# Gated block: chunked delta-rule recurrence, attention, merge and output projection

A Trainium2 kernel in Tile, and a series of changes to it. Each change is traced through the code, then its result is given.

`run_plan` walks a list of products. For each one it loads weights in chunks, splits them into a rounded high part and a remainder (`wh`, `wl`), and accumulates on TensorE into `acc` tiles, for most products of a two-slot PSUM pool. The generators in `side` (`normalise`, `group_decay`, `duo_front`) and `back` (`group_back`, `start_att`, `gate`, `attend`, `turn_merged`) are advanced by `pump`, so their instructions fall in the code between the chunks of the products. `duo_front` builds the operands of the recurrence for two tiles of a group. `group_back` solves the triangular systems through the DRAM tiles `nb` and `rb`, then steps four chunks of 64 tokens. Tracked reads and writes of each tile give the semaphore waits; pool tags with few slots, and the `queue` edges, decide what else must wait.

## The inputs

The reference program's inputs, by name, type and shape:

~~~text
x: float32 [1, 256, 2048]
pre_norm_g: float32 [1, 2048]
post_norm_g: float32 [1, 2048]
w_in: float32 [1, 2048, 12288]
mu_rkv: float32 [1, 3, 1024]
mu_wa: float32 [1, 2, 2048]
w0: float32 [1, 1024]
w1: float32 [1, 2048, 64]
w2: float32 [1, 64, 1024]
a0: float32 [1, 1024]
a1: float32 [1, 2048, 64]
a2: float32 [1, 64, 1024]
k_k: float32 [1, 1024]
k_a: float32 [1, 1024]
r_k: float32 [1, 16, 64]
ln_x_g: float32 [1, 1024]
ln_x_b: float32 [1, 1024]
rel_bias: float32 [1, 16, 513]
w_branch_rwkv: float32 [1, 1024, 2048]
w_branch_attn: float32 [1, 1024, 2048]
b_merge: float32 [1, 2, 2048]
w_out: float32 [1, 2048, 2048]
~~~

## The kernel

This version passes the check below. Parts that the changes do not touch are left out, as marked.

~~~python
from collections import deque
from contextlib import ExitStack
import concourse.bass as bass
import concourse.tile as tile
from concourse import mybir
from concourse.masks import make_identity
from concourse._compat import with_exitstack
F32 = mybir.dt.float32
F32R = mybir.dt.float32r
AF = mybir.ActivationFunctionType
ALU = mybir.AluOpType
AX = mybir.AxisListType
PSUM = bass.MemoryType.PSUM
DRAM = bass.MemoryType.DRAM
QF = 2
QB = 2
BQ = 2
BD = 1
NR = 3
NH = 4
NL = 4
ZI = 6
NWARM = 11
FIRST = ((0, 1), (1, 1), (2, 2))
ORDER = "q0 r2 v0 z0 v1 r6 r0 z2 q2 r4 q4 q6 z4 z6"
P = 128
D = 2048
DB = 1024
T = 256
C = 64
KT = D // P
KB = DB // P
DECAY = 0.606531
NORM_EPS = 1e-6
GN_EPS = 64e-5
V_PRE, V_MUW, V_MUA = 0, 16, 32
V_MUR, V_MUK, V_MUV = 48, 56, 64
V_A0, V_KK, V_KA, V_RK, V_LG, V_LB = 72, 80, 88, 96, 104, 112
NV = 120
H_A0, H_KA = 0, 8
O_R, O_K, O_V, O_ZR, O_Q, O_KA, O_VA, O_ZA, O_MR, O_MA = (
    0, 1024, 2048, 3072, 4096, 5120, 6144, 7168, 8192, 10240)
@with_exitstack
def kernel_body(ctx: ExitStack, tc, x, xt, vecs, w_in, wa1, w2, a2, w0, rel, w_br, w_ba, w_out, post_g, bm, out):
    nc = tc.nc
    PE, ACT, DVE, POOL = nc.tensor, nc.scalar, nc.vector, nc.gpsimd
    cp = ctx.enter_context(tc.tile_pool(name="cp", bufs=1))
    st = ctx.enter_context(tc.tile_pool(name="st", bufs=3))
    bg = ctx.enter_context(tc.tile_pool(name="bg", bufs=1))
    tp = ctx.enter_context(tc.tile_pool(name="tp", bufs=2))
    pm = ctx.enter_context(tc.tile_pool(name="pm", bufs=2, space=PSUM))
    ps = ctx.enter_context(tc.tile_pool(name="ps", bufs=4, space=PSUM))
    dr = ctx.enter_context(tc.tile_pool(name="dr", bufs=2, space=DRAM))
    def small(name):
        return ps.tile([P, 512], F32, tag="sm", name=name)
    def col(t, o):
        return t[:, o:o + 1]
    ahead = {}
    def queue(ins, go=True):
        e = ins.ins.engine
        if go and e in ahead:
            tc.add_manual_dep(ins.ins, ahead[e].name, mybir.DependencyInfo(
                mybir.DependencyClass.NoSync, mybir.DependencyReason.DATA), reason="queue")
        if go:
            ahead[e] = ins.ins
    def split(h, l, src, go=False):
        queue(ACT.activation(h, src, AF.Copy), go)
        queue(DVE.tensor_tensor(l, src, h.bitcast(F32), op=ALU.subtract), go)
    def w_tile(nm):
        return st.tile([P, 4, 256], F32, tag="raw", name=f"raw_{nm}", bufs=NR)
    def w_load(src, k0, c0, nm):
        t = w_tile(nm)
        nc.sync.dma_start(t, src[k0 * P:(k0 + 4) * P, c0:c0 + 256].rearrange("(k p) c -> p k c", p=P))
        return t
    def wide_chunks(src, c0, nm):
        def load(g):
            t = w_tile(f"{nm}{g}")
            nc.sync.dma_start(t.rearrange("p k c -> p (k c)").rearrange("p (k c) -> p k c", k=2),
                              src[g * 256:(g + 1) * 256, c0:c0 + 512].rearrange("(k p) c -> p k c", p=P))
            return t
        return [lambda g=g: load(g) for g in range(src.shape[0] // 256)]
    def chunks(src, ktiles, c0, nm):
        return [lambda g=g: w_load(src, g * 4, c0, f"{nm}{g}") for g in range(ktiles // 4)]
    vt = cp.tile([P, NV], F32, name="vt")
    nc.scalar.dma_start(vt, vecs)
    raw8 = bg.tile([P, 8, 4, 256], F32, tag="hth", name="raw8")
    hn = []
    hr = [bg.tile([P, n, 2, T], F32R, tag=t, name=f"hr_{t}") for t, n in (("A", 8), ("yrl", 4), ("yrh", 4))]
    xT = [bg.tile([P, 8, T], F32, tag=t, name=f"xT_{t}") for t in ("UV", "R")]
    xs2 = bg.tile([P, 4, T], F32, tag="bon", name="xs2")
    warm = cp.tile([P, 2], F32, name="warm")
    DVE.memset(warm, 1.0)
    ACT.activation(warm[:, 0:1], warm[:, 1:2], AF.Sqrt)
    wo = tp.tile([P, P], F32, tag="kk", name="wo")
    DVE.memset(wo, 1.0)
    wp = small("wp")
    for n in range(NWARM):
        PE.matmul(wp[:, 0:P], wo, wo, start=True, stop=True)
    def h_raw(k):
        t = hr[0][:, k] if k < 8 else hr[1 + (k - 8) // 4][:, k % 4]
        return t[:, 0, :], t[:, 1, :]
    def h_norm(k):
        return hn[0][:, k]
    def first_raw(g):
        def f(wh, wl):
            xg = xT[g // 2][:, (g % 2) * 4:(g % 2) * 4 + 4, :]
            raw = raw8[:, 2 * g]
            for k, n in FIRST if g == 0 else ((0, 4),):
                rows = slice((4 * g + k) * P, (4 * g + k + n) * P)
                queue(nc.sync.dma_start(xg[:, k:k + n, :], xt[rows, :].rearrange("(k p) t -> p k t", p=P)))
                queue((nc.sync if g else nc.scalar).dma_start(raw[:, k:k + n, :], w_in[rows, O_K:O_K + 256].rearrange("(k p) c -> p k c", p=P)))
            for k, n in FIRST if g == 0 else ((0, 4),):
                for i in range(k, k + n):
                    kk = 4 * g + i
                    hk = h_raw(kk)
                    queue(ACT.activation(hk[0], xg[:, i, :], AF.Copy, scale=col(vt, V_PRE + kk)), not g)
                    queue(DVE.scalar_tensor_tensor(hk[1], xg[:, i, :], col(vt, V_PRE + kk), hk[0].bitcast(F32),
                                                   op0=ALU.mult, op1=ALU.subtract), not g)
                split(wh[:, k:k + n, :], wl[:, k:k + n, :], raw[:, k:k + n, :], not g)
        f.whole = True
        return f
    def second_raw(g):
        def f(wh, wl):
            raw = raw8[:, 2 * g + 1]
            queue(nc.sync.dma_start(raw, w_in[g * 512:(g + 1) * 512, O_R:O_R + 256].rearrange("(k p) c -> p k c", p=P)))
            split(wh, wl, raw, not g)
            xg = xT[g // 2][:, (g % 2) * 4:(g % 2) * 4 + 4, :]
            if g == 0:
                queue(ACT.activation(xs2, xg, AF.Square))
            else:
                sq = bg.tile([P, 4, T], F32, tag=("v", "s", "v")[g - 1], name=f"xsq{g}")
                ACT.activation(sq, xg, AF.Square)
                DVE.tensor_tensor(xs2, xs2, sq, op=ALU.add)
        f.whole = True
        return f
    ident = cp.tile([P, P], F32, name="ident")
    make_identity(nc, ident)
    rones = tp.tile([P, 2, T], F32, tag="zs", name="rones", bufs=1)
    ones = rones[:, 1, 0:P]
    POOL.memset(ones, 1.0)
    onesb = cp.tile([P, P], F32, name="onesb")
# ... lines 142 to 144 left out
    onesr = cp.tile([P, P], F32R, name="onesr")
    DVE.tensor_copy(onesr, onesb)
    cen = cp.tile([P, P], F32, name="cen")
    DVE.scalar_tensor_tensor(cen, onesb, -1.0 / 64.0, ident, op0=ALU.mult, op1=ALU.add)
    eps = cp.tile([P, 3], F32, name="eps")
# ... lines 150 to 152 left out
    cum = cp.tile([P, 2, 65], F32, name="cum")
# ... lines 154 to 160 left out
    msk = cp.tile([P, 2, C], F32, name="msk")
    mtmp = tp.tile([P, 2, C], F32, tag="ta", name="mtmp")
# ... lines 163 to 166 left out
    m16 = cp.tile([P, C], F32, name="m16")
    POOL.memset(m16, 0.0)
    mt2 = tp.tile([P, C], F32, tag="ta", name="mt2")
# ... lines 170 to 177 left out
    om = cp.tile([P, 24], F32, name="om")
    DVE.tensor_scalar(om, vt[:, V_MUR:V_MUR + 24], -1.0, 1.0, op0=ALU.mult, op1=ALU.add)
    hv = cp.tile([P, 16], F32, name="hv")
    for o, v in ((H_A0, V_A0), (H_KA, V_KA)):
        DVE.tensor_scalar_mul(hv[:, o:o + 8], vt[:, v:v + 8], 0.5)
    side, back = deque(), deque()
    def step(d, n):
        while n > 0 and d:
            try:
                next(d[0])
                n -= 1
            except StopIteration:
                d.popleft()
    def pump(n):
        nonlocal turn
        turn += 1
        step(side, n)
        if turn % BD == 0:
            step(back, BQ)
    def drain():
        step(side, 10 ** 9)
        step(back, 10 ** 9)
    turn = 0
    plan = []
    def product(nm, raws, act, token_major, done=None, quota=1, before=None, wide=False, first=False):
        plan.append(dict(nm=nm, raws=raws, act=act, tm=token_major, done=done, quota=quota, before=before, wide=wide, first=first))
    def project(nm, c0, done, token_major=False, quota=1, **kw):
        product(nm, chunks(w_in, KT, c0, nm), kw.pop("act", h_norm), token_major, done, quota, **kw)
    def matmuls(acc, q, m, kk, k, wh, wl, first, last):
        a = q["act"](kk)
        ms = slice(m * P, (m + 1) * P)
# ... lines 209 to 222 left out
    def run_plan():
        steps = [(q, g) for g in range(4) for q in plan[:2]] + [(q, g) for q in plan[2:] for g in range(len(q["raws"]))]
        parts = {}
        def prepare(n):
            q, g = steps[n]
            if q is plan[-1] and g == len(q["raws"]) - 1:
                wh = bg.tile([P, 4, 256], F32R, tag="v", name="wh_last")
                wl = bg.tile([P, 4, 256], F32R, tag="bon", name="wl_last")
            else:
                wh, wl = (st.tile([P, 4, 256], F32R, tag=t, name=f"{t}_{q['nm']}{g}", bufs=n) for t, n in (("wh", NH), ("wl", NL)))
# ... lines 233 to 239 left out
        for n, (q, g) in enumerate(steps):
# ... lines 241 to 243 left out
            if g == 0:
# ... lines 245 to 248 left out
                else:
                    q["acc"] = pm.tile([P, 2, 512], F32, tag="mm", name=f"acc_{q['nm']}")
# ... lines 251 to 291 left out
    def norm_factor():
        DVE.tensor_tensor(xs2[:, 0:2, :], xs2[:, 0:2, :], xs2[:, 2:4, :], op=ALU.add)
        DVE.tensor_tensor(xs2[:, 0, :], xs2[:, 0, :], xs2[:, 1, :], op=ALU.add)
        pb = small("rb")
        PE.matmul(pb[:, :T], ones, xs2[:, 0, :], start=True, stop=True)
        ACT.activation(rbc, pb[:, :T], AF.Sqrt, scale=1.0 / D, bias=eps[:, 0:1])
        DVE.reciprocal(rbc, rbc)
    def normalise():
        hn.append(bg.tile([P, KT, 2, T], F32R, tag="hth", name="hn"))
        for g in range(4):
            xg = xT[g // 2][:, (g % 2) * 4:(g % 2) * 4 + 4, :]
            hg = hn[0][:, 4 * g:4 * g + 4]
            for i in range(4):
                DVE.scalar_tensor_tensor(xg[:, i, :], xg[:, i, :], col(vt, V_PRE + 4 * g + i), rbc, op0=ALU.mult, op1=ALU.mult)
            split(hg[:, :, 0, :], hg[:, :, 1, :], xg)
            yield
        RA.append(bg.tile([P, 2 * DB], F32, tag="R", name="RA"))
        nc.sync.dma_start(RA[0][64:128, DB:2 * DB], a2)
        POOL.memset(RA[0][0:64, DB:2 * DB], 0.0)
    def take(out, acc, raw=False):
        if raw:
            DVE.tensor_tensor(out, acc[:, :, 0:256], rb2, op=ALU.mult)
        else:
            ACT.activation(out, acc[:, :, 256:512], AF.Copy)
            DVE.tensor_tensor(out, acc[:, :, 0:256], out, op=ALU.add)
    w2e = bg.tile([65, DB], F32, tag="w2", name="w2e")
    RA = []
    zw = cp.tile([65, T], F32, name="zw")
    za = cp.tile([P, T], F32, name="za")
    POOL.memset(za[0:64, :], 0.0)
    POOL.memset(zw[64:65, :], 1.0)
    lab = []
    def lora_weights(q):
        if not q:
            ab = bg.tile([P, 8, 256], F32, tag="AB1", name="lab0")
            lab.extend((ab[:, 0:4], ab[:, 4:8]))
        else:
            lab.extend(bg.tile([P, 4, 256], F32, tag=t, name=f"lab_{t}") for t in ("Y", "s"))
        for g in (2 * q, 2 * q + 1):
            queue(nc.sync.dma_start(lab[g][:, :, 0:128], wa1[g * 512:(g + 1) * 512, :].rearrange("(k p) c -> p k c", p=P)))
    def lora_raw(g):
        def f(wh, wl):
            ab = lab[g]
            for n, o in ((0, V_MUW), (1, V_MUA)):
                mu = vt[:, o + 4 * g:o + 4 * g + 4].unsqueeze(2).to_broadcast([P, 4, 64])
                DVE.tensor_tensor(ab[:, :, 128 + 64 * n:192 + 64 * n], ab[:, :, 64 * n:64 * n + 64], mu, op=ALU.mult)
            split(wh, wl, ab)
        f.whole = True
        return f
    def lora_done(acc):
        sh = tp.tile([P, 2, T + 1], F32, tag="xs", name="lsh", bufs=2)
        POOL.memset(sh[:, :, 0:1], 0.0)
        take(sh[:, :, 1:T + 1], acc, True)
        t = tp.tile([P, T], F32, tag="ta", name="lz")
        DVE.tensor_tensor(t, sh[:, 0, 1:T + 1], sh[:, 1, 1:T + 1], op=ALU.subtract)
        DVE.tensor_tensor(t[0:64], t[0:64], sh[0:64, 1, 0:T], op=ALU.add)
        DVE.tensor_tensor(za[64:128], t[64:128], sh[64:128, 1, 0:T], op=ALU.add)
        ACT.activation(zw[0:64, :], t[0:64], AF.Tanh)
    yrt = []
    def yr(j):
        return yrt[0][:, j] if j < 4 else yrt[j // 2 - 1][:, j % 2]
    G = [None, None]
    HS = (slice(0, 64), slice(64, 128))
    SB = cp.tile([P, 4, 2, C], F32, name="SB")
    POOL.memset(SB, 0.0)
    def group_new(g):
        d = {}
        d["AB"] = [bg.tile([P, 2, 4, 4, C], F32, tag=(("AB0", "AB1"), ("yrl", "yrh"))[g][q], name=f"AB{g}{q}") for q in range(2)]
        d["v"] = bg.tile([P, 4, T], F32, tag="v", name=f"v{g}")
        d["bon"] = bg.tile([P, 4, T], F32, tag="bon", name=f"bon{g}")
        d["f"] = bg.tile([P, 4, 4], F32, tag="f", name=f"f{g}", bufs=2)
        d["s"] = bg.tile([P, 2, 512], F32, tag="s", name=f"s{g}")
        d["k"], d["r"] = {}, {}
        return d
    def group_decay(g):
        d = G[g]
        for i in range(2):
            p = small(f"lw{g}{i}")
            PE.matmul(p, zw[0:65, i * P:(i + 1) * P], w2e[0:65, g * 512:(g + 1) * 512], start=True, stop=True)
            ACT.activation(d["s"][:, i, :], p, AF.Tanh, scale=0.5)
            DVE.tensor_scalar(d["s"][:, i, :], d["s"][:, i, :], 0.5, 0.5, op0=ALU.mult, op1=ALU.add)
            yield
    def head_sums(sq, nm):
        hi, lo = (tp.tile([P, 2, T], F32R, tag="ta", name=f"{nm}{n}") for n in "hl")
        split(hi, lo, sq)
        p = small(nm)
        for n, t in enumerate((hi, lo)):
            PE.matmul(p, onesr, t.rearrange("p m t -> p (m t)"), start=n == 0, stop=n == 1)
        return p
    def duo_front(j0):
        g = j0 // 4
        d = G[g]
        q0 = j0 % 4
        qs = slice(q0, q0 + 2)
        k, r = d["k"][q0], d["r"][q0]
        if "A" not in d:
            d["A"] = bg.tile([P, 2, 4, 4, 2, C], F32, tag="A", name=f"A{g}")
            d["UV"] = bg.tile([P, 2, 4, 4, C], F32, tag="UV", name=f"UV{g}")
            for h in range(2):
                POOL.memset(d["UV"][HS[h], h], 0.0)
        AB, A, v, UV = d["AB"][q0 // 2], d["A"], d["v"], d["UV"]
        def ab(n, hs=slice(0, P)):
            return AB[hs, :, :, n, :].rearrange("p j c t -> p (j c) t")
        def ch(t, hs=slice(0, P)):
            return t[hs].rearrange("p j (c t) -> p (j c) t", c=4)
        sq = tp.tile([P, 2, T], F32, tag="kk", name=f"sq{j0}")
        for m in range(2):
            ACT.activation(sq[:, m, :], k[:, m, :], AF.Square, scale=col(vt, V_KK + j0 + m))
        pn = head_sums(sq, f"pn{j0}")
        rn = tp.tile([P, 2, T], F32, tag="rn", name=f"rn{j0}", bufs=1)
        ACT.activation(rn.rearrange("p m t -> p (m t)"), pn, AF.Sqrt)
        yield
        pp = tp.tile([P, 8, 65], F32, tag="pp", name=f"pp{j0}")
        iv = tp.tile([P, 8, C], F32, tag="iv", name=f"iv{j0}", bufs=1)
        ta = tp.tile([P, 2, T], F32, tag="ta", name=f"ta{j0}")
        for m in range(2):
            pc = small(f"pc{j0}{m}")
            for i in range(2):
                PE.matmul(pc[:, i * 130:(i + 1) * 130], d["s"][:, i, (q0 + m) * P:(q0 + m + 1) * P],
                          cum.rearrange("p c t -> p (c t)"), start=True, stop=True)
            pcv = pc[:, 0:260].rearrange("p (c t) -> p c t", c=4)
            ACT.activation(pp[:, 4 * m:4 * m + 4, :], pcv, AF.Exp, scale=-DECAY)
            ACT.activation(iv[:, 4 * m:4 * m + 4, :], pcv[:, :, 1:65], AF.Exp, scale=DECAY)
            pa = small(f"pa{j0}{m}")
            PE.matmul(pa[:, :T], RA[0][:, DB + (j0 + m) * P:DB + (j0 + m + 1) * P], za, start=True, stop=True)
# ... lines 417 to 422 left out
        fr = tp.tile([P, 8], F32, tag="fr", name=f"fr{j0}")
# ... lines 424 to 429 left out
        kk = tp.tile([P, 2, T], F32, tag="kk", name=f"kk{j0}")
        for m in range(2):
            DVE.scalar_tensor_tensor(kk[:, m, :], k[:, m, :], col(vt, V_KK + j0 + m), rn[:, m, :], op0=ALU.mult, op1=ALU.mult)
        DVE.scalar_tensor_tensor(ab(0), ch(kk), -1.0, pp[:, :, 0:64], op0=ALU.mult, op1=ALU.mult)
        yield
        DVE.scalar_tensor_tensor(kk, ta, 1.0, kk, op0=ALU.add, op1=ALU.mult)
        for h in range(2):
            DVE.scalar_tensor_tensor(ab(2 + h, HS[h]), ch(kk, HS[h]), 0.5, iv[HS[h]], op0=ALU.mult, op1=ALU.mult)
        yield
        for m in range(2):
            DVE.tensor_scalar(ta[:, m, :], ta[:, m, :], 1.0, col(hv, H_KA + j0 + m), op0=ALU.subtract, op1=ALU.mult)
        DVE.scalar_tensor_tensor(k, ta, 1.0, k, op0=ALU.add, op1=ALU.mult)
        for h in range(2):
            DVE.tensor_tensor(ab(3 - h, HS[h]), ch(k, HS[h]), iv[HS[h]], op=ALU.mult)
        yield
        for m in range(2):
            DVE.scalar_tensor_tensor(r[:, m, :], r[:, m, :], col(vt, V_RK + j0 + m), k[:, m, :], op0=ALU.mult, op1=ALU.mult)
        pb = head_sums(r, f"pb{j0}")
        DVE.tensor_tensor(d["bon"][:, qs, :], pb.rearrange("p (m t) -> p m t", m=2), v[:, qs, :], op=ALU.mult)
        yield
        for m in range(2):
            jj = q0 + m
            pv = small(f"pv{j0}{m}")
            for c in range(4):
                for h in range(2):
                    PE.matmul(pv[HS[1 - h], c * C:(c + 1) * C], v[:, jj, c * C:(c + 1) * C], cen[:, HS[h]], start=True, stop=True)
            ACT.activation(UV[64:128, 0, jj].rearrange("p c v -> p (c v)"), pv[64:128, 0:256], AF.Copy)
            ACT.activation(UV[0:64, 1, jj].rearrange("p c v -> p (c v)"), pv[0:64, 0:256], AF.Copy)
            yield
            pA = [small(f"pA{j0}{m}{h}") for h in range(2)]
# ... lines 460 to 466 left out
            yield
        if q0:
            back.append(group_back(g))
            if g:
                back.append(start_att())
    def group_back(g):
        d = G[g]
        AB, A, UV = d["AB"], d["A"], d["UV"]
        Au = A.rearrange("p h j c a t -> p h (j c) a t")
        nb = dr.tile([2, 4, 16, 16, 16], F32, tag="nb", name=f"nb{g}")
        rb = dr.tile([2, 4, 16, 16, 16], F32, tag="rb", name=f"rb{g}")
        for h in range(2):
            for b in range(4):
                p0 = 64 * h + 16 * b
                nc.sync.dma_start(nb[h, b].rearrange("u i j -> i u j"), Au[p0:p0 + 16, h, :, 0, 16 * b:16 * b + 16])
        N = tp.tile([P, 16, 16], F32, tag="Z2", name=f"N{g}", bufs=3)
        nc.sync.dma_start(N.rearrange("p i j -> p (i j)"), nb.rearrange("h b u i j -> (h b u) (i j)"))
        S = tp.tile([P, 16, 16], F32, tag="Z2", name=f"S{g}", bufs=3)
        pr = tp.tile([P, 256], F32, tag="kk", name=f"pr{g}")
        POOL.memset(S, 0.0)
        POOL.memset(S.rearrange("p i j -> p (i j)")[:, 0:256:17], 1.0)
        R = RA[0][:, 0:DB].rearrange("p (u t) -> p u t", u=16)
# ... lines 489 to 495 left out
            DVE.tensor_reduce(S[:, i, i + 1:16], pv, axis=AX.X, op=ALU.add)
            if i % 5 == 0:
                yield
        nc.sync.dma_start(rb.rearrange("h b u i j -> (h b u) (i j)"), S.rearrange("p i j -> p (i j)"))
        for h in range(2):
            for b in range(4):
                p0 = 64 * h + 16 * b
                nc.sync.dma_start(R[p0:p0 + 16, :, 16 * b:16 * b + 16], rb[h, b].rearrange("u i j -> i u j"))
        yield
        Rq = [R[:, q * 8:q * 8 + 8, :] for q in range(2)]
        A2, B2 = [slice(64 * h, 64 * h + 32) for h in range(2)], [slice(64 * h + 32, 64 * h + 64) for h in range(2)]
        p1, p2, p3, p4, Zt, Z2 = ([None, None] for _ in range(6))
        for q in range(2):
            Tj = tp.tile([P, 8, C], F32, tag="pp", name=f"T{g}{q}")
            DVE.transpose(Tj.rearrange("p u t -> p (u t)"), Rq[q].rearrange("p u t -> p (u t)"))
            p1[q] = small(f"z{g}{q}")
            for u in range(8):
                for h in range(2):
                    PE.matmul(p1[q][HS[h], u * C:(u + 1) * C], Au[HS[h], h, q * 8 + u, 0, :], Tj[HS[h], u, :], start=True, stop=True)
        yield
        for q in range(2):
            Zt[q] = tp.tile([P, 8, C], F32, tag="W", name=f"Z{g}{q}", bufs=2)
            DVE.tensor_tensor(Zt[q], p1[q].rearrange("p (u t) -> p u t", u=8), m16.unsqueeze(1).to_broadcast([P, 8, C]), op=ALU.mult)
            p2[q] = small(f"xx{g}{q}")
            for u in range(8):
                for h in range(2):
                    PE.matmul(p2[q][HS[h], u * C:(u + 1) * C], Zt[q][HS[h], u, :], Rq[q][HS[h], u, :], start=True, stop=True)
        yield
        for q in range(2):
            DVE.tensor_tensor(Rq[q], p2[q].rearrange("p (u t) -> p u t", u=8), Rq[q], op=ALU.add)
            T2 = tp.tile([P, 8, 32], F32, tag="Z2", name=f"T2{g}{q}", bufs=3)
            DVE.transpose(T2, Rq[q][:, :, 0:32])
            p3[q] = small(f"z2{g}{q}")
            for u in range(8):
                for h in range(2):
                    PE.matmul(p3[q][B2[h], u * 32:(u + 1) * 32], Au[A2[h], h, q * 8 + u, 0, 32:64], T2[A2[h], u, :], start=True, stop=True)
        yield
        for q in range(2):
            Z2 = tp.tile([P, 8, 32], F32, tag="Z2", name=f"Z2{g}{q}", bufs=3)
            ACT.activation(Z2[32:64].rearrange("p u t -> p (u t)"), p3[q][32:64, 0:256], AF.Copy)
            DVE.tensor_copy(Z2[96:128].rearrange("p u t -> p (u t)"), p3[q][96:128, 0:256])
            p4[q] = small(f"x2{g}{q}")
            for u in range(8):
                for h in range(2):
                    PE.matmul(p4[q][A2[h], u * 32:(u + 1) * 32], Z2[B2[h], u, :], Rq[q][B2[h], u, 32:64], start=True, stop=True)
        yield
        for q in range(2):
            ACT.activation(Rq[q][0:32, :, 32:64], p4[q][0:32, 0:256].rearrange("p (u t) -> p u t", u=8), AF.Copy)
            DVE.tensor_copy(Rq[q][64:96, :, 32:64], p4[q][64:96, 0:256].rearrange("p (u t) -> p u t", u=8))
        yield
        BTs = []
        for c in range(3):
            BTs.append(tp.tile([P, 4, P], F32, tag="BT", name=f"BT{g}{c}", bufs=3))
            pt = small(f"pt{g}{c}")
            for jj in range(4):
                PE.transpose(pt[:, jj * P:(jj + 1) * P], AB[jj // 2][:, jj % 2, c, 2:4, :].rearrange("p a t -> p (a t)"), ident)
            ACT.activation(BTs[c].rearrange("p j t -> p (j t)"), pt, AF.Copy)
        yield
        Y = bg.tile([P, 4, 4, C], F32, tag=("Y", "v")[g], name=f"Y{g}")
        d["Y"] = Y
        for c in range(4):
            pw = small(f"pw{g}{c}")
            for jj in range(4):
                for h in range(2):
                    PE.matmul(pw[HS[h], jj * C:(jj + 1) * C], A[:, h, jj, c, 0, :], UV[:, h, jj, c, :], start=jj == 0, stop=jj == 3 and not c)
            for jj in range(4):
                for h in range(2):
                    if c:
                        PE.matmul(pw[HS[h], jj * C:(jj + 1) * C], AB[jj // 2][:, jj % 2, c, 0, :], SB[:, jj, h, :], start=False, stop=jj == 3)
            W = tp.tile([P, 4, C], F32, tag="W", name=f"W{g}{c}", bufs=2)
            ACT.activation(W.rearrange("p j t -> p (j t)"), pw[:, 0:256], AF.Copy)
            pu = small(f"pu{g}{c}")
            for jj in range(4):
                for h in range(2):
                    PE.matmul(pu[HS[h], jj * C:(jj + 1) * C], R[HS[h], jj * 4 + c, :], W[HS[h], jj, :], start=True, stop=True)
            puv = pu[:, 0:256].rearrange("p (j t) -> p j t", j=4)
            DVE.tensor_copy(UV[HS[0], 0, :, c], puv[HS[0]])
            ACT.activation(UV[HS[1], 1, :, c], puv[HS[1]], AF.Copy)
            yield
            py = small(f"py{g}{c}")
            for jj in range(4):
                for h in range(2):
                    if c:
                        PE.matmul(py[HS[h], jj * C:(jj + 1) * C], SB[:, jj, h, :], AB[jj // 2][:, jj % 2, c, 1, :], start=jj == 0, stop=False)
            if c < 3:
                pg = small(f"pg{g}{c}")
# ... lines 582 to 584 left out
            for jj in range(4):
                for h in range(2):
                    PE.matmul(py[HS[h], jj * C:(jj + 1) * C], UV[:, h, jj, c, :], A[:, h, jj, c, 1, :], start=jj == 0 and not c, stop=jj == 3)
            if c < 3:
                pgv = pg[:, 0:256].rearrange("p (j t) -> p j t", j=4)
                for h in range(2):
                    fb = d["f"][HS[h], :, c].unsqueeze(2).to_broadcast([C, 4, C])
                    src = pgv[HS[h]]
                    sh = SB[HS[h], :, h, :]
                    if c:
                        DVE.tensor_tensor(sh, src, sh, op=ALU.add)
                        src = sh
                    DVE.tensor_tensor(sh, src, fb, op=ALU.mult)
            ACT.activation(Y[:, :, c, :], py[:, 0:256].rearrange("p (j t) -> p j t", j=4), AF.Copy)
            yield
        Yf = Y.rearrange("p j c t -> p j (c t)")
        for q in range(2):
            sq = tp.tile([P, 2, T], F32, tag="kk", name=f"ysq{g}{q}")
            ACT.activation(sq, Yf[:, 2 * q:2 * q + 2, :], AF.Square, scale=0.125)
            pvr = small(f"pvr{g}{q}")
            for m in range(2):
                PE.matmul(pvr[:, m * T:(m + 1) * T], onesb, sq[:, m, :], start=True, stop=True)
            rs = tp.tile([P, 2, T], F32, tag="pp", name=f"rs{g}{q}")
            ACT.activation(rs.rearrange("p m t -> p (m t)"), pvr, AF.Sqrt, bias=eps[:, 1:2])
# ... lines 609 to 621 left out
    def rkv(j0, what):
        g = j0 // 4
        d = G[g]
        q0 = j0 % 4
        def done(acc):
            nmk = "rkv"[what]
            xs = tp.tile([P, 2, T + 1], F32, tag="xs", name=f"xs{nmk}{j0}", bufs=2)
            POOL.memset(xs[:, :, 0:1], 0.0)
            take(xs[:, :, 1:T + 1], acc, j0 == 0 or (j0, what) == (2, 1))
            if what == 2:
                dst = d["v"][:, q0:q0 + 2, :]
            else:
                dst = tp.tile([P, 2, T], F32, tag=nmk, name=f"{nmk}{j0}")
                d[nmk][q0] = dst
            for m in range(2):
                j = j0 + m
                ACT.activation(dst[:, m, :], xs[:, m, 1:T + 1], AF.Copy, scale=col(om, 8 * what + j))
                DVE.scalar_tensor_tensor(dst[:, m, :], xs[:, m, 0:T], col(vt, V_MUR + 8 * what + j), dst[:, m, :], op0=ALU.mult, op1=ALU.add)
            if what == 2:
                side.append(duo_front(j0))
        return done
    kept = []
    def r0_done(acc):
        norm_factor()
        side.append(normalise())
        G[0] = group_new(0)
        nc.sync.dma_start(w2e[0:64, :], w2)
        nc.sync.dma_start(w2e[64:65, :], w0)
        rkv(0, 1)(kept[0])
        rkv(0, 0)(acc)
    product("k0", [first_raw(q) for q in range(4)], h_raw, False, kept.append, first=True)
    product("r0", [second_raw(q) for q in range(4)], h_raw, False, r0_done, first=True)
    def v0_raw(g):
        def f():
            t = w_tile(f"v0{g}")
            queue(nc.sync.dma_start(t, w_in[g * 512:(g + 1) * 512, O_V:O_V + 256].rearrange("(k p) c -> p k c", p=P)))
            if g in (1, 2):
                lora_weights(g - 1)
            return t
        return f
    product("v0", [v0_raw(g) for g in range(4)], h_raw, False, lambda acc: rkv(0, 2)(acc), quota=0)
    def lora_end(acc):
        lora_done(acc)
        side.insert(0, group_decay(0))
    product("lora", [lora_raw(q) for q in range(4)], h_raw, False, lora_end)
    def project_rkv(j0):
        def fresh():
            if j0 == 4:
                G[1] = group_new(1)
                side.append(group_decay(1))
        project(f"k{j0}", O_K + j0 * P, lambda acc: rkv(j0, 1)(acc), quota=QF, before=fresh, act=h_raw if j0 == 2 else h_norm)
        project(f"r{j0}", O_R + j0 * P, lambda acc: rkv(j0, 0)(acc), quota=QF)
        project(f"v{j0}", O_V + j0 * P, lambda acc: rkv(j0, 2)(acc), quota=QF)
    def z_gate(acc, nm, z):
        take(z, acc)
        th = tp.tile([P, 2, T], F32, tag="ta", name=f"th{nm}")
        ACT.activation(th, z, AF.Tanh, scale=0.5)
        DVE.scalar_tensor_tensor(z, th, 1.0, z, op0=ALU.add, op1=ALU.mult)
        return z
    def gate(j0, z):
        y = G[j0 // 4]["Y"].rearrange("p j c t -> p j (c t)")[:, j0 % 4:j0 % 4 + 2, :]
        DVE.scalar_tensor_tensor(z, y, 0.5, z, op0=ALU.mult, op1=ALU.mult)
        hl = yrt[0][:, j0:j0 + 2] if j0 < 4 else yrt[j0 // 2 - 1]
        split(hl[:, :, 0, :], hl[:, :, 1, :], z)
        yield
    def project_zr(j0):
        def done(acc):
            if not yrt:
                yrt.extend(bg.tile([P, n, 2, T], F32R, tag=t, name=f"yr_{t}") for t, n in (("AB1", 4), ("w2", 2), ("s", 2)))
            z = tp.tile([P, 2, T], F32, tag="iv" if j0 == ZI else "xs", name=f"zr{j0}", bufs=1 if j0 == ZI else 2)
            z_gate(acc, f"r{j0}", z)
            if "ready" in G[j0 // 4]:
                step([gate(j0, z)], 1)
            else:
                back.append(gate(j0, z))
        project(f"zr{j0}", O_ZR + j0 * P, done, quota=QB)
    va = []
    def project_va(n):
        def done(acc):
            ACT.activation(va[0][:, n * 512:(n + 1) * 512], acc[:, 0, :], AF.Copy)
            DVE.tensor_copy(va[1][:, n * 512:(n + 1) * 512], acc[:, 1, :])
        def first_va():
            t = bg.tile([P, 2, DB], F32, tag="AB0", name="va")
            va.extend((t[:, 0, :], t[:, 1, :]))
        product(f"va{n}", wide_chunks(w_in, O_VA + n * 512, f"va{n}"), h_norm, True, done, quota=QB, before=None if n else first_va, wide=True)
    ya = []
    def attend(j0, q, k, z):
        E = bg.tile([P, 4, T], F32, tag=("Y", "bon")[j0 // 2 % 2], name=f"E{j0}")
# ... lines 710 to 714 left out
        for m in range(2):
# ... lines 716 to 721 left out
            S = att[0][:, 2 * m:2 * m + 2, :]
            mx = tp.tile([P, 4, 3], F32, tag="mx", name=f"mx{j}")
# ... lines 724 to 740 left out
        for m in range(2):
            S = att[0][:, 2 * m:2 * m + 2, :]
# ... lines 743 to 755 left out
        for m in range(2):
            j = j0 + m
            yg = tp.tile([P, T], F32, tag="rn", name=f"ya{j}", bufs=1)
# ... lines 759 to 762 left out
    def place(n):
        while not att:
            step(back, 1)
        return late[0][:, n]
    late = []
    def got(j0, **kw):
        t = tiles[j0]
        t.update(kw)
        if len(t) == 3:
            a = attend(j0, t["q"], t["k"], t["z"])
            (back if ya else later).append(a)
    def project_qk(j0):
        def done(what, tag):
            def f(acc):
                if j0 < 4:
                    t = tp.tile([P, 2, T], F32, tag=tag, name=f"a{what}{j0}")
                else:
                    t = place(j0 - 4 + (what == "k"))
                take(t, acc)
                got(j0, **{what: t})
            return f
        project(f"q{j0}", O_Q + j0 * P, done("q", "k"), quota=QB)
        project(f"ak{j0}", O_KA + j0 * P, done("k", "r"), quota=QB)
    def project_za(j0):
        def done(acc):
            if j0 < 4:
                z = tp.tile([P, 2, T], F32, tag="BT" if j0 else "zs", name=f"za{j0}", bufs=3 if j0 else 1)
            else:
                z = place(2 + j0 // 2)
            got(j0, z=z_gate(acc, f"a{j0}", z))
        project(f"za{j0}", O_ZA + j0 * P, done, quota=QB)
    later = []
    att = []
    def start_att():
        late.append(bg.tile([P, 6, 2, T], F32, tag="A", name="late"))
        att.extend(bg.tile([P, 4, 384], F32, tag=t, name=f"att_{t}") for t in ("yrl", "yrh"))
        ya.extend(bg.tile([P, 4, 2, T], F32R, tag=t, name=f"ya_{t}") for t in ("UV", "R"))
        back.extend(later)
        later.clear()
        yield
# ... lines 803 to 808 left out
    def start_merge():
        drain()
        mg.append(bg.tile([P, KT, T], F32R, tag="A", name="mgh"))
        mg.extend(bg.tile([P, KB, T], F32R, tag=t, name=f"mgl_{t}") for t in ("AB0", "yrl"))
    def turn_merged(c, t):
        for i in range(2):
            pm_t = small(f"tm{c}{i}")
            for u in range(2):
                for m in range(2):
                    PE.transpose(pm_t[:, u * T + m * P:u * T + (m + 1) * P], t[:, m, (2 * i + u) * P:(2 * i + u + 1) * P], ident)
            j = 4 * c + 2 * i
            split(mg[0][:, j:j + 2, :], mg[1 + j // 8][:, j % 8:j % 8 + 2, :], pm_t.rearrange("p (u t) -> p u t", u=2))
            yield
    for c in range(4):
        ts = {}
        def load_bias(w, c=c, ts=ts):
            def f():
                if not (c or w):
                    start_merge()
                bb = tp.tile([P, 512], F32, tag="bb", name=f"bb{w}{c}")
                ts["b"] = bb
                tc.keep_in_program_order(nc.sync.dma_start(bb, bm[w * D + c * 512:w * D + (c + 1) * 512].partition_broadcast(P)))
                if not w:
                    if c % 2:
                        ts[0], ts[1] = (bg.tile([P, 2, 512], F32, tag=t, name=f"g{c}_{t}") for t in ("Y", "bon"))
                    else:
                        g = bg.tile([P, 2, 2, 512], F32, tag="yrh", name=f"g{c}")
                        ts[0], ts[1] = g[:, 0], g[:, 1]
            return f
        def dm(w, c=c, ts=ts):
            def f(acc):
                t = ts[w]
                DVE.tensor_tensor(t, acc, ts["b"].unsqueeze(1).to_broadcast([P, 2, 512]), op=ALU.add)
                ACT.activation(t, t, AF.Tanh, scale=0.5)
            return f
        def du(w, c=c, ts=ts):
            def f(acc):
                DVE.scalar_tensor_tensor(ts[w], ts[w], 1.0, acc, op0=ALU.add, op1=ALU.mult)
                if w:
                    DVE.tensor_tensor(ts[0], ts[0], ts[1], op=ALU.add)
                    back.append(turn_merged(c, ts[0]))
            return f
        def wide(nm, src, k0, act, done, before=None):
            product(nm, wide_chunks(src, k0, nm), act, True, done, before=before, wide=True)
        wide(f"mr{c}", w_in, O_MR + c * 512, h_norm, dm(0), load_bias(0))
# ... lines 854 to 857 left out
    def start_out():
        fin["x"] = [bg.tile([P, D], F32, tag=t, name=f"xr_{t}") for t in ("yrh", "AB1")]
        fin["og"] = bg.tile([P, 2, D], F32, tag="hth", name="og")
        fin["gb"] = bg.tile([P, D], F32, tag="UV", name="gb")
        fin["so"] = cp.tile([P, 2, 5], F32, name="so")
        fin["sv"] = cp.tile([P, 2, 3], F32, name="sv")
        nc.scalar.dma_start(fin["gb"], post_g.partition_broadcast(P))
        for i in range(2):
            nc.scalar.dma_start(fin["x"][i], x[i * P:(i + 1) * P, :])
    def out_part(acc, cs, n, i):
        jk = tp.tile([P, 512], F32, tag="kk", name=f"jk{n}{i}")
        ACT.activation(jk[:, 0:cs.stop - cs.start], acc, AF.Square, accum_out=fin["so"][:, i, n:n + 1])
        DVE.tensor_tensor(fin["og"][:, i, cs], acc, fin["gb"][:, cs], op=ALU.mult)
    def out_last(acc, i):
        sv, og, xr, cs = fin["sv"][:, i, :], fin["og"], fin["x"][i], slice(1792, 2048)
        jk = tp.tile([P, 512], F32, tag="kk", name=f"jk4{i}")
# ... lines 874 to 889 left out
    def wide_done(n):
        def f(acc):
            for i in range(2):
                out_part(acc[:, i, :], slice(n * 512, (n + 1) * 512), n, i)
        return f
    def out_done(acc):
        for i in range(2):
            out_part(acc[:, i, 0:256], slice(1536, 1792), 3, i)
            sv = fin["sv"][:, i, 0:1]
            DVE.tensor_reduce(sv, fin["so"][:, i, 0:4], axis=AX.X, op=ALU.add)
            DVE.tensor_scalar(sv, sv, 1.0 / D, eps[:, 2:3], op0=ALU.mult, op1=ALU.add)
    def mg_act(k):
        return mg[0][:, k, :], mg[1 + k // 8][:, k % 8, :]
# ... lines 903 to 907 left out
def kernel(**inputs):
# ... lines 909 to 912 left out
    def cols(v):
        return v.reshape(-1, P).T
# ... lines 915 to 928 left out
    for n, v in arrays.items():
        ins[n + "_d"] = v
        args.append(nc.dram_tensor(n + "_d", v.shape, F32, kind="ExternalInput").ap())
    out = nc.dram_tensor("out_d", (T, D), F32, kind="ExternalOutput").ap()
# ... lines 933 to 937 left out
~~~

## The check

Each version is built for the chip and then run in the instruction-level simulator with its race detector on. The run must end, and the outputs must be finite and agree with the reference within bounds. A version can fail by a data race (a PSUM bank conflict among them), a semaphore race, a deadlock, NaN or inf, wrong values, a read of memory that it has not written, or a refusal by the build. The simulator fills memory that was never written with NaN and refuses most reads of bytes that still belong to an earlier tile. Tile gives a tile its slot at its first write; tiles of one tag take their slots in the order in which the code first writes them, while other ready work may be reordered; a deadlock over slots is found when the kernel is built.

## Change 1, to the kernel above

~~~diff
--- before.py
+++ after.py
@@ -22,7 +22,7 @@
 ZI = 6
 NWARM = 11
 FIRST = ((0, 1), (1, 1), (2, 2))
-ORDER = "q0 r2 v0 z0 v1 r6 r0 z2 q2 r4 q4 q6 z4 z6"
+ORDER = "q0 r2 v0 z0 v1 r6 r0 z2 q2 q4 q6 z4 r4 z6"
 P = 128
 D = 2048
 DB = 1024
@@ -478,9 +478,9 @@
         for h in range(2):
             for b in range(4):
                 p0 = 64 * h + 16 * b
-                nc.sync.dma_start(nb[h, b].rearrange("u i j -> i u j"), Au[p0:p0 + 16, h, :, 0, 16 * b:16 * b + 16])
+                nc.scalar.dma_start(nb[h, b].rearrange("u i j -> i u j"), Au[p0:p0 + 16, h, :, 0, 16 * b:16 * b + 16])
         N = tp.tile([P, 16, 16], F32, tag="Z2", name=f"N{g}", bufs=3)
-        nc.sync.dma_start(N.rearrange("p i j -> p (i j)"), nb.rearrange("h b u i j -> (h b u) (i j)"))
+        nc.scalar.dma_start(N.rearrange("p i j -> p (i j)"), nb.rearrange("h b u i j -> (h b u) (i j)"))
         S = tp.tile([P, 16, 16], F32, tag="Z2", name=f"S{g}", bufs=3)
         pr = tp.tile([P, 256], F32, tag="kk", name=f"pr{g}")
         POOL.memset(S, 0.0)
@@ -496,11 +496,11 @@
             DVE.tensor_reduce(S[:, i, i + 1:16], pv, axis=AX.X, op=ALU.add)
             if i % 5 == 0:
                 yield
-        nc.sync.dma_start(rb.rearrange("h b u i j -> (h b u) (i j)"), S.rearrange("p i j -> p (i j)"))
+        nc.scalar.dma_start(rb.rearrange("h b u i j -> (h b u) (i j)"), S.rearrange("p i j -> p (i j)"))
         for h in range(2):
             for b in range(4):
                 p0 = 64 * h + 16 * b
-                nc.sync.dma_start(R[p0:p0 + 16, :, 16 * b:16 * b + 16], rb[h, b].rearrange("u i j -> i u j"))
+                nc.scalar.dma_start(R[p0:p0 + 16, :, 16 * b:16 * b + 16], rb[h, b].rearrange("u i j -> i u j"))
         yield
         Rq = [R[:, q * 8:q * 8 + 8, :] for q in range(2)]
         A2, B2 = [slice(64 * h, 64 * h + 32) for h in range(2)], [slice(64 * h + 32, 64 * h + 64) for h in range(2)]
~~~

The change moves "r4" later in ORDER, between "z4" and "z6", and issues the nb, N, rb and R transfers of group_back from nc.scalar instead of nc.sync. Two things are to be checked: whether each read of nb and rb starts only after all the writes it needs have landed, and whether zr4 and the tiles around it obtain their "xs" slots in the new order.

`nb` receives eight transfers, one per `(h, b)`, each of 16 × 16 × 16 values, and `N` reads all 32,768. One transfer then writes `S` to `rb`, and eight reads of `rb[h, b]` each fill a 16-column block of `R`. Writer and reader touch the same DRAM tile, so the read-after-write edge becomes a wait for the writers' full completion count, whichever engine issues them. The Trainium skill's page "DMA: Bandwidth & Descriptors" states that a shared queue does not order dependent DMAs, so leaving `nc.sync` gives up no order. Each group has its own `nb` and `rb` tile.

`"xs"` has two slots, and after the `rkv` tiles its first writes are `zr2`, `zr0`, `zr4`, in the old ORDER and the new; `ZI = 6` puts `zr6` in `"iv"`. `zr4` takes the slot that `gate` frees by splitting `zr2`, which needs only group 0's `Y` and `yrt[0]`. The tiles now ahead, from `q4`, `q6` and `z4`, go through `place` into `late`. Group 1's `Y` is kept longer, but its tag `"v"` is next wanted by `wh_last`, in the plan's last chunk.

Verdict: it passes the check.

Result: the version passed the check.

## Change 2, to the kernel above

~~~diff
--- before.py
+++ after.py
@@ -122,15 +122,17 @@
     def second_raw(g):
         def f(wh, wl):
             raw = raw8[:, 2 * g + 1]
-            queue(nc.sync.dma_start(raw, w_in[g * 512:(g + 1) * 512, O_R:O_R + 256].rearrange("(k p) c -> p k c", p=P)))
-            split(wh, wl, raw, not g)
+            nc.sync.dma_start(raw, w_in[g * 512:(g + 1) * 512, O_R:O_R + 256].rearrange("(k p) c -> p k c", p=P))
+            split(wh, wl, raw)
             xg = xT[g // 2][:, (g % 2) * 4:(g % 2) * 4 + 4, :]
             if g == 0:
-                queue(ACT.activation(xs2, xg, AF.Square))
+                tc.keep_in_program_order(ACT.activation(xs2, xg, AF.Square))
             else:
                 sq = bg.tile([P, 4, T], F32, tag=("v", "s", "v")[g - 1], name=f"xsq{g}")
                 ACT.activation(sq, xg, AF.Square)
                 DVE.tensor_tensor(xs2, xs2, sq, op=ALU.add)
+            if g > 1:
+                lora_weights(g - 2)
         f.whole = True
         return f
     ident = cp.tile([P, P], F32, name="ident")
~~~

The change takes the load, split and first Square of second_raw out of queue, keeps that Square in program order, and calls lora_weights from second_raw for g of 2 and 3. Two things are to be checked: whether lab, filled from second_raw and v0_raw, gives lora_raw complete tiles and later "AB1", "Y" and "s" tiles their slots, and whether xs2 receives its first Square before any add.

`second_raw(2)` calls `lora_weights(0)` and `second_raw(3)` calls `lora_weights(1)`, so `lab[0]` to `lab[3]` are allocated and loaded there. `v0_raw(1)` and `v0_raw(2)` repeat the calls. They append four entries that no `lora_raw(g)` indexes; never written, these take no slot. They also reload columns `0:128` of `lab[0]` to `lab[3]` with the same `wa1` rows, behind write-after-write edges. `lora_raw` fills columns 128 to 255 before its split reads all 256. In the `queue` chain `first_raw(3)`'s loads now follow `lab[1]`'s, whose `"AB1"` slot is empty. Under `"s"` the order is `xsq2`, `lab_s`, `s0`: the add in `second_raw(2)` frees the first, and `s0` needs `zw`, hence finished lora products. `AB01` and `Y0` are written later still, in `duo_front(2)` and `group_back(0)`.

The `g == 0` Square writes all of `xs2`. The three adds for `g` of 1, 2 and 3 each read and rewrite `xs2`, so read-after-write edges put the Square first. Of the plan's chunks, program order puts only `first_raw(0)` and its own split ahead of it, and these use two of the four `wh` slots.

Verdict: it passes the check.

Result: the version passed the check.

## Change 3, on top of change 1

~~~diff
--- before.py
+++ after.py
@@ -107,26 +107,26 @@
             raw = raw8[:, 2 * g]
             for k, n in FIRST if g == 0 else ((0, 4),):
                 rows = slice((4 * g + k) * P, (4 * g + k + n) * P)
-                queue(nc.sync.dma_start(xg[:, k:k + n, :], xt[rows, :].rearrange("(k p) t -> p k t", p=P)))
-                queue((nc.sync if g else nc.scalar).dma_start(raw[:, k:k + n, :], w_in[rows, O_K:O_K + 256].rearrange("(k p) c -> p k c", p=P)))
+                nc.sync.dma_start(xg[:, k:k + n, :], xt[rows, :].rearrange("(k p) t -> p k t", p=P))
+                (nc.sync if g else nc.scalar).dma_start(raw[:, k:k + n, :], w_in[rows, O_K:O_K + 256].rearrange("(k p) c -> p k c", p=P))
             for k, n in FIRST if g == 0 else ((0, 4),):
                 for i in range(k, k + n):
                     kk = 4 * g + i
                     hk = h_raw(kk)
-                    queue(ACT.activation(hk[0], xg[:, i, :], AF.Copy, scale=col(vt, V_PRE + kk)), not g)
-                    queue(DVE.scalar_tensor_tensor(hk[1], xg[:, i, :], col(vt, V_PRE + kk), hk[0].bitcast(F32),
-                                                   op0=ALU.mult, op1=ALU.subtract), not g)
-                split(wh[:, k:k + n, :], wl[:, k:k + n, :], raw[:, k:k + n, :], not g)
+                    ACT.activation(hk[0], xg[:, i, :], AF.Copy, scale=col(vt, V_PRE + kk))
+                    DVE.scalar_tensor_tensor(hk[1], xg[:, i, :], col(vt, V_PRE + kk), hk[0].bitcast(F32),
+                                             op0=ALU.mult, op1=ALU.subtract)
+                split(wh[:, k:k + n, :], wl[:, k:k + n, :], raw[:, k:k + n, :])
         f.whole = True
         return f
     def second_raw(g):
         def f(wh, wl):
             raw = raw8[:, 2 * g + 1]
-            queue(nc.sync.dma_start(raw, w_in[g * 512:(g + 1) * 512, O_R:O_R + 256].rearrange("(k p) c -> p k c", p=P)))
-            split(wh, wl, raw, not g)
+            nc.sync.dma_start(raw, w_in[g * 512:(g + 1) * 512, O_R:O_R + 256].rearrange("(k p) c -> p k c", p=P))
+            split(wh, wl, raw)
             xg = xT[g // 2][:, (g % 2) * 4:(g % 2) * 4 + 4, :]
             if g == 0:
-                queue(ACT.activation(xs2, xg, AF.Square))
+                ACT.activation(xs2, xg, AF.Square)
             else:
                 sq = bg.tile([P, 4, T], F32, tag=("v", "s", "v")[g - 1], name=f"xsq{g}")
                 ACT.activation(sq, xg, AF.Square)
~~~

The change removes queue from the loads, activations and splits of first_raw and second_raw, leaving it on the loads of v0_raw and lora_weights. Two things are to be checked: whether the wh and wl slots come free in the order their splits need, and whether the loads still chained by queue can be placed among the unchained ones so that every slot they wait for is released.

`steps` alternates `k0` and `r0` through four values of `g`, and `NH = NL = 4`. The tiles for `k00`, `r00`, `k01` and `r01` take empty slots; one for the `k02` tile is freed by the matmuls that read `k00`. Those need `h_raw(0)` to `h_raw(3)` and `k00`'s split. Every load behind them has its own region, `raw8[:, 2 * g]`, `raw8[:, 2 * g + 1]` or a slice of `xT`, and waits for no slot. For its `wh` and `wl` slots step n + 4 therefore waits only on earlier steps. Inside a split `l` reads `h`, and `hk[1]` reads `hk[0]`, so read-after-write edges keep the order without `queue`.

The remaining SP chain is `raw_v00`; `raw_v01`, `lab[0]`, `lab[1]`; `raw_v02`, `lab[2]`, `lab[3]`; `raw_v03`. The first three raws fill the empty `NR = 3` slots. `lab0` and `lab_Y` are first in their tags. `lab_s` follows `xsq2`, freed by the `g == 2` add, whose inputs come from unchained loads. `raw_v03` needs `v00`'s split, the ninth `wh` tile, whose slot is freed by matmuls on `k0` and `r0`. No slot in the chain is released by a load behind it.

Verdict: it passes the check.

Result: the version passed the check.

## Change 4, on top of change 1

~~~diff
--- before.py
+++ after.py
@@ -184,8 +184,7 @@
     def step(d, n):
         while n > 0 and d:
             try:
-                next(d[0])
-                n -= 1
+                n -= next(d[0]) or 1
             except StopIteration:
                 d.popleft()
     def pump(n):
@@ -365,17 +364,21 @@
         return d
     def group_decay(g):
         d = G[g]
+        if not g:
+            yield QF
         for i in range(2):
             p = small(f"lw{g}{i}")
             PE.matmul(p, zw[0:65, i * P:(i + 1) * P], w2e[0:65, g * 512:(g + 1) * 512], start=True, stop=True)
             ACT.activation(d["s"][:, i, :], p, AF.Tanh, scale=0.5)
             DVE.tensor_scalar(d["s"][:, i, :], d["s"][:, i, :], 0.5, 0.5, op0=ALU.mult, op1=ALU.add)
             yield
-    def head_sums(sq, nm):
+    def head_parts(sq, nm):
         hi, lo = (tp.tile([P, 2, T], F32R, tag="ta", name=f"{nm}{n}") for n in "hl")
         split(hi, lo, sq)
+        return hi, lo
+    def head_sums(parts, nm):
         p = small(nm)
-        for n, t in enumerate((hi, lo)):
+        for n, t in enumerate(parts):
             PE.matmul(p, onesr, t.rearrange("p m t -> p (m t)"), start=n == 0, stop=n == 1)
         return p
     def duo_front(j0):
@@ -397,7 +400,9 @@
         sq = tp.tile([P, 2, T], F32, tag="kk", name=f"sq{j0}")
         for m in range(2):
             ACT.activation(sq[:, m, :], k[:, m, :], AF.Square, scale=col(vt, V_KK + j0 + m))
-        pn = head_sums(sq, f"pn{j0}")
+        parts = head_parts(sq, f"pn{j0}")
+        yield
+        pn = head_sums(parts, f"pn{j0}")
         rn = tp.tile([P, 2, T], F32, tag="rn", name=f"rn{j0}", bufs=1)
         ACT.activation(rn.rearrange("p m t -> p (m t)"), pn, AF.Sqrt)
         yield
@@ -444,9 +449,13 @@
         yield
         for m in range(2):
             DVE.scalar_tensor_tensor(r[:, m, :], r[:, m, :], col(vt, V_RK + j0 + m), k[:, m, :], op0=ALU.mult, op1=ALU.mult)
-        pb = head_sums(r, f"pb{j0}")
+        parts = head_parts(r, f"pb{j0}")
+        yield
+        pb = head_sums(parts, f"pb{j0}")
         DVE.tensor_tensor(d["bon"][:, qs, :], pb.rearrange("p (m t) -> p m t", m=2), v[:, qs, :], op=ALU.mult)
         yield
+        while g and "solved" not in G[0]:
+            yield
         for m in range(2):
             jj = q0 + m
             pv = small(f"pv{j0}{m}")
@@ -512,7 +521,7 @@
             for u in range(8):
                 for h in range(2):
                     PE.matmul(p1[q][HS[h], u * C:(u + 1) * C], Au[HS[h], h, q * 8 + u, 0, :], Tj[HS[h], u, :], start=True, stop=True)
-        yield
+        yield BQ
         for q in range(2):
             Zt[q] = tp.tile([P, 8, C], F32, tag="W", name=f"Z{g}{q}", bufs=2)
             DVE.tensor_tensor(Zt[q], p1[q].rearrange("p (u t) -> p u t", u=8), m16.unsqueeze(1).to_broadcast([P, 8, C]), op=ALU.mult)
@@ -520,7 +529,7 @@
             for u in range(8):
                 for h in range(2):
                     PE.matmul(p2[q][HS[h], u * C:(u + 1) * C], Zt[q][HS[h], u, :], Rq[q][HS[h], u, :], start=True, stop=True)
-        yield
+        yield BQ
         for q in range(2):
             DVE.tensor_tensor(Rq[q], p2[q].rearrange("p (u t) -> p u t", u=8), Rq[q], op=ALU.add)
             T2 = tp.tile([P, 8, 32], F32, tag="Z2", name=f"T2{g}{q}", bufs=3)
@@ -529,7 +538,7 @@
             for u in range(8):
                 for h in range(2):
                     PE.matmul(p3[q][B2[h], u * 32:(u + 1) * 32], Au[A2[h], h, q * 8 + u, 0, 32:64], T2[A2[h], u, :], start=True, stop=True)
-        yield
+        yield BQ
         for q in range(2):
             Z2 = tp.tile([P, 8, 32], F32, tag="Z2", name=f"Z2{g}{q}", bufs=3)
             ACT.activation(Z2[32:64].rearrange("p u t -> p (u t)"), p3[q][32:64, 0:256], AF.Copy)
@@ -538,11 +547,11 @@
             for u in range(8):
                 for h in range(2):
                     PE.matmul(p4[q][A2[h], u * 32:(u + 1) * 32], Z2[B2[h], u, :], Rq[q][B2[h], u, 32:64], start=True, stop=True)
-        yield
+        yield BQ
         for q in range(2):
             ACT.activation(Rq[q][0:32, :, 32:64], p4[q][0:32, 0:256].rearrange("p (u t) -> p u t", u=8), AF.Copy)
             DVE.tensor_copy(Rq[q][64:96, :, 32:64], p4[q][64:96, 0:256].rearrange("p (u t) -> p u t", u=8))
-        yield
+        yield BQ
         BTs = []
         for c in range(3):
             BTs.append(tp.tile([P, 4, P], F32, tag="BT", name=f"BT{g}{c}", bufs=3))
@@ -550,7 +559,7 @@
             for jj in range(4):
                 PE.transpose(pt[:, jj * P:(jj + 1) * P], AB[jj // 2][:, jj % 2, c, 2:4, :].rearrange("p a t -> p (a t)"), ident)
             ACT.activation(BTs[c].rearrange("p j t -> p (j t)"), pt, AF.Copy)
-        yield
+        yield BQ
         Y = bg.tile([P, 4, 4, C], F32, tag=("Y", "v")[g], name=f"Y{g}")
         d["Y"] = Y
         for c in range(4):
@@ -564,6 +573,7 @@
                         PE.matmul(pw[HS[h], jj * C:(jj + 1) * C], AB[jj // 2][:, jj % 2, c, 0, :], SB[:, jj, h, :], start=False, stop=jj == 3)
             W = tp.tile([P, 4, C], F32, tag="W", name=f"W{g}{c}", bufs=2)
             ACT.activation(W.rearrange("p j t -> p (j t)"), pw[:, 0:256], AF.Copy)
+            yield BQ
             pu = small(f"pu{g}{c}")
             for jj in range(4):
                 for h in range(2):
@@ -571,7 +581,7 @@
             puv = pu[:, 0:256].rearrange("p (j t) -> p j t", j=4)
             DVE.tensor_copy(UV[HS[0], 0, :, c], puv[HS[0]])
             ACT.activation(UV[HS[1], 1, :, c], puv[HS[1]], AF.Copy)
-            yield
+            yield BQ
             py = small(f"py{g}{c}")
             for jj in range(4):
                 for h in range(2):
@@ -596,7 +606,8 @@
                         src = sh
                     DVE.tensor_tensor(sh, src, fb, op=ALU.mult)
             ACT.activation(Y[:, :, c, :], py[:, 0:256].rearrange("p (j t) -> p j t", j=4), AF.Copy)
-            yield
+            yield BQ
+        d["solved"] = True
         Yf = Y.rearrange("p j c t -> p j (c t)")
         for q in range(2):
             sq = tp.tile([P, 2, T], F32, tag="kk", name=f"ysq{g}{q}")
@@ -825,7 +836,7 @@
             def f():
                 if not (c or w):
                     start_merge()
-                bb = tp.tile([P, 512], F32, tag="bb", name=f"bb{w}{c}")
+                bb = tp.tile([P, 512], F32, tag="xs", name=f"bb{w}{c}", bufs=2)
                 ts["b"] = bb
                 tc.keep_in_program_order(nc.sync.dma_start(bb, bm[w * D + c * 512:w * D + (c + 1) * 512].partition_broadcast(P)))
                 if not w:
~~~

The change lets yields carry a cost in step, splits head_sums around a yield, holds group 1's duo_front until "solved" is set, and moves bb to "xs". Two things are to be checked: whether "solved" is set in time for side to advance before place or drain depends on it, and whether the "ta" slots of hi and lo, held across a yield, are released to the tiles that follow.

`step` charges a plain yield 1 and `yield BQ` 2, so one turn carries `group_back(0)` over one `yield BQ`. Before `d["solved"] = True` it meets six in the solve and three in each of four `c`, 18 turns, plus a few plain yields at two per turn. `duo_front(2)` appends it without entering the hold, since `g` is 0. A held `duo_front(4)` spends its quota on plain yields, so a turn still ends. `place` is first needed by `q4`, and ORDER puts 52 chunks at `quota=QB` ahead of it. After the flag, `duo_front(4)` has four yields left and `duo_front(6)` eleven printed ones, two per turn. `group_back(1)` and `start_att` are thus in `back` before `place`, and well before `start_merge` calls `drain`.

`hi` and `lo` take both `"ta"` slots. Their readers after the yield are two matmuls into one `small` tile, whose slot waits on no later `"ta"` tile. A `th` written meanwhile by `z_gate` waits for its slot only on those matmuls; its `acc` was already read by `take`. `ta` itself is last read by the update of `k`, before the second pair. `bb00` asks for an `"xs"` slot after `start_merge` has called `drain`, so the gates that free the `zr` tiles stand before it.

Verdict: it passes the check.

Result: the version passed the check.

## Change 5, on top of change 4

~~~diff
--- before.py
+++ after.py
@@ -454,8 +454,6 @@
         pb = head_sums(parts, f"pb{j0}")
         DVE.tensor_tensor(d["bon"][:, qs, :], pb.rearrange("p (m t) -> p m t", m=2), v[:, qs, :], op=ALU.mult)
         yield
-        while g and "solved" not in G[0]:
-            yield
         for m in range(2):
             jj = q0 + m
             pv = small(f"pv{j0}{m}")
@@ -607,7 +605,6 @@
                     DVE.tensor_tensor(sh, src, fb, op=ALU.mult)
             ACT.activation(Y[:, :, c, :], py[:, 0:256].rearrange("p (j t) -> p j t", j=4), AF.Copy)
             yield BQ
-        d["solved"] = True
         Yf = Y.rearrange("p j c t -> p j (c t)")
         for q in range(2):
             sq = tp.tile([P, 2, T], F32, tag="kk", name=f"ysq{g}{q}")
~~~

The change removes the "solved" flag and the loop in duo_front that made group 1 yield until group_back(0) had set it. Two things are to be checked: whether the "sm" slots taken by pv and pA can be evacuated and returned to group_back(0), and whether group_back(0) can finish its reads of the old UV and A tiles before group 1's tiles take their slots.

`ps` gives `"sm"` four slots, first written in code order. `pump` steps `side` before `back`, and a `yield BQ` spends the whole `BQ = 2`, so `duo_front(4)` crosses two plain yields while `group_back(0)` crosses one stage. With the loop gone it runs on from `pb4` to `pv40`, `pA400` and `pA401`, which all stand in the code before `pg00` of `group_back(0)`. `pb4` empties into `bon1`, `pv40` into `UV1`, the `pA` pair into `A1`. Those tags have one slot each, held by `bon0`, `UV0` and `A0`, so four of four `"sm"` slots stay occupied.

`group_back(0)` still has to read `UV0` and `A0`: in the `py` matmuls of `c == 0`, written after `pg00`, and in `pw` and `py` for `c` of 1 to 3. `bon0` also awaits this back half. All those PSUM tiles come behind `pg00` under `"sm"`. So `pg00` waits for a slot of `pb4`, `pv40` or the `pA` pair, these wait for `bon1`, `UV1` and `A1`, and those wait for reads that wait for `pg00`. The circle is closed and the build finds a slot deadlock.

Verdict: it deadlocks.

Result: the version deadlocked.

~~~text
DeadlockException: Deadlock detected!
Tile UV1_1799 (needed by I-1800, InstMemset from kernel.py::394) is waiting for a slot of tag 'UV' of pool 'bg' (bufs=1); all of that tag's slots are held by UV0_886.
Tile bon1_1238 (needed by I-2099, InstTensorTensor from kernel.py::455) is waiting for a slot of tag 'bon' of pool 'bg' (bufs=1); all of that tag's slots are held by bon0_476.
Tile A1_1798 (needed by I-2154, InstTensorTensor from kernel.py::472) is waiting for a slot of tag 'A' of pool 'bg' (bufs=1); all of that tag's slots are held by A0_885.
Tile pg00_2157 (needed by I-2158, InstMatmult from kernel.py::592) is waiting for a slot of tag 'sm' of pool 'ps' (bufs=4); all of that tag's slots are held by pA400_2144, pA401_2145, pb4_2096, pv40_2133.
[cut]
~~~

## Change 6, on top of change 3

~~~diff
--- before.py
+++ after.py
@@ -21,8 +21,8 @@
 NL = 4
 ZI = 6
 NWARM = 11
-FIRST = ((0, 1), (1, 1), (2, 2))
-ORDER = "q0 r2 v0 z0 v1 r6 r0 z2 q2 q4 q6 z4 r4 z6"
+FIRST = ((0, 2), (2, 2))
+ORDER = "q0 r2 v0 z0 v1 r6 r0 z2 q2 r4 q4 q6 z4 z6"
 P = 128
 D = 2048
 DB = 1024
@@ -55,17 +55,9 @@
         return ps.tile([P, 512], F32, tag="sm", name=name)
     def col(t, o):
         return t[:, o:o + 1]
-    ahead = {}
-    def queue(ins, go=True):
-        e = ins.ins.engine
-        if go and e in ahead:
-            tc.add_manual_dep(ins.ins, ahead[e].name, mybir.DependencyInfo(
-                mybir.DependencyClass.NoSync, mybir.DependencyReason.DATA), reason="queue")
-        if go:
-            ahead[e] = ins.ins
-    def split(h, l, src, go=False):
-        queue(ACT.activation(h, src, AF.Copy), go)
-        queue(DVE.tensor_tensor(l, src, h.bitcast(F32), op=ALU.subtract), go)
+    def split(h, l, src):
+        ACT.activation(h, src, AF.Copy)
+        DVE.tensor_tensor(l, src, h.bitcast(F32), op=ALU.subtract)
     def w_tile(nm):
         return st.tile([P, 4, 256], F32, tag="raw", name=f"raw_{nm}", bufs=NR)
     def w_load(src, k0, c0, nm):
@@ -126,11 +118,13 @@
             split(wh, wl, raw)
             xg = xT[g // 2][:, (g % 2) * 4:(g % 2) * 4 + 4, :]
             if g == 0:
-                ACT.activation(xs2, xg, AF.Square)
+                tc.keep_in_program_order(ACT.activation(xs2, xg, AF.Square))
             else:
                 sq = bg.tile([P, 4, T], F32, tag=("v", "s", "v")[g - 1], name=f"xsq{g}")
                 ACT.activation(sq, xg, AF.Square)
                 DVE.tensor_tensor(xs2, xs2, sq, op=ALU.add)
+            if g > 1:
+                lora_weights(g - 2)
         f.whole = True
         return f
     ident = cp.tile([P, P], F32, name="ident")
@@ -328,7 +322,7 @@
         else:
             lab.extend(bg.tile([P, 4, 256], F32, tag=t, name=f"lab_{t}") for t in ("Y", "s"))
         for g in (2 * q, 2 * q + 1):
-            queue(nc.sync.dma_start(lab[g][:, :, 0:128], wa1[g * 512:(g + 1) * 512, :].rearrange("(k p) c -> p k c", p=P)))
+            nc.sync.dma_start(lab[g][:, :, 0:128], wa1[g * 512:(g + 1) * 512, :].rearrange("(k p) c -> p k c", p=P))
     def lora_raw(g):
         def f(wh, wl):
             ab = lab[g]
@@ -500,7 +494,7 @@
         for h in range(2):
             for b in range(4):
                 p0 = 64 * h + 16 * b
-                nc.scalar.dma_start(R[p0:p0 + 16, :, 16 * b:16 * b + 16], rb[h, b].rearrange("u i j -> i u j"))
+                nc.sync.dma_start(R[p0:p0 + 16, :, 16 * b:16 * b + 16], rb[h, b].rearrange("u i j -> i u j"))
         yield
         Rq = [R[:, q * 8:q * 8 + 8, :] for q in range(2)]
         A2, B2 = [slice(64 * h, 64 * h + 32) for h in range(2)], [slice(64 * h + 32, 64 * h + 64) for h in range(2)]
@@ -651,15 +645,7 @@
         rkv(0, 0)(acc)
     product("k0", [first_raw(q) for q in range(4)], h_raw, False, kept.append, first=True)
     product("r0", [second_raw(q) for q in range(4)], h_raw, False, r0_done, first=True)
-    def v0_raw(g):
-        def f():
-            t = w_tile(f"v0{g}")
-            queue(nc.sync.dma_start(t, w_in[g * 512:(g + 1) * 512, O_V:O_V + 256].rearrange("(k p) c -> p k c", p=P)))
-            if g in (1, 2):
-                lora_weights(g - 1)
-            return t
-        return f
-    product("v0", [v0_raw(g) for g in range(4)], h_raw, False, lambda acc: rkv(0, 2)(acc), quota=0)
+    project("v0", O_V, lambda acc: rkv(0, 2)(acc), act=h_raw, quota=0)
     def lora_end(acc):
         lora_done(acc)
         side.insert(0, group_decay(0))
@@ -827,7 +813,7 @@
                     start_merge()
                 bb = tp.tile([P, 512], F32, tag="bb", name=f"bb{w}{c}")
                 ts["b"] = bb
-                tc.keep_in_program_order(nc.sync.dma_start(bb, bm[w * D + c * 512:w * D + (c + 1) * 512].partition_broadcast(P)))
+                nc.scalar.dma_start(bb, bm[w * D + c * 512:w * D + (c + 1) * 512].partition_broadcast(P))
                 if not w:
                     if c % 2:
                         ts[0], ts[1] = (bg.tile([P, 2, 512], F32, tag=t, name=f"g{c}_{t}") for t in ("Y", "bon"))
~~~

The change removes queue, loads v0 through project, calls lora_weights from second_raw, merges two FIRST pieces, restores ORDER, returns the R loads to nc.sync and moves bb loads to nc.scalar. Two things are to be checked: whether lab's tiles obtain their "AB1", "Y" and "s" slots at the earlier point, and whether each bb load's slot is released by work that does not wait behind it on ACT.

`lora_weights(0)` now runs in `second_raw(2)` and `lora_weights(1)` in `second_raw(3)`, and `v0`'s plain `chunks` no longer call it, so `lab` holds exactly four entries. The `"AB1"` and `"Y"` tiles are the first of their tags. Under `"s"` `xsq2` comes first and `lab_s` second; the `g == 2` add that frees `xsq2` is written in `second_raw(2)`, from `xT` and `xs2` alone. `s0` needs `zw`, which comes from `lora_done`, so the splits of `lab` have been read. `AB01` and `Y0` follow in `duo_front(2)` and `group_back(0)`.

`"bb"` has two slots. `bb00` and `bb10` take them empty; `bb01` needs the slot of `bb00`, read once, by the DVE add in `dm(0)`. That add takes `acc` of `mr0`, whose matmuls need ACT splits of `mr0`'s own chunks. The Trainium skill's page "PSUM — Partial Sum Buffer" calls the ScalarE queue strict FIFO, so such splits must stand ahead of the load. They do: `bb01` belongs to `mr1`, later in the plan, its load is not ready before that add, and no split of `mr0` reads a `bb` tile. The same holds for each further pair.

Verdict: it passes the check.

Result: the version passed the check.
